# A change to a kernel

A Trainium2 kernel in raw Bass. Each change is traced through the code before it is run; then its result is given, and at the end why.

## The inputs

From the reference program:

~~~python
D_MODEL = 1024
BATCH = 1
SEQ = 256
DEPTH = 2
DEC_BATCH = 1
DEC_SEQ = 64
PAST_LEN = 512
CHUNK = 64
N_A_LAYERS = DEPTH // 2
N_B_LAYERS = DEPTH - N_A_LAYERS
N_DENSE = (DEPTH + 1) // 2
N_MOE = DEPTH // 2
GDN_HEADS = 8
GDN_DK = 128
GDN_DV = 128
GDN_QK_W = GDN_HEADS * GDN_DK
GDN_V_W = GDN_HEADS * GDN_DV
GDN_CONV_DIM = 2 * GDN_QK_W + GDN_V_W
GDN_IN_W = GDN_CONV_DIM + GDN_V_W + 2 * GDN_HEADS
CONV_W = 4
FOX_HEADS = 16
FOX_HEAD_DIM = D_MODEL // FOX_HEADS
FOX_W = FOX_HEADS * FOX_HEAD_DIM
KV_PROJ_W = 2 * FOX_W + FOX_HEADS
Q_BLOCK = 128
D_FF = 2816
N_EXPERTS = 8
TOP_K = 2
D_FF_EXPERT = 2816
NORM_EPS = 1e-6
kernel_name = "yoco_gdn_fox_stream_step"
~~~

The reference program's inputs, by name, type and shape:

~~~text
x_prompt: float32 [1, 256, 1024]
x_sample: float32 [1, 64, 1024]
c_prompt: float32 [1, 1024]
c_sample: float32 [1, 1024]
cache_k: float32 [1, 512, 16, 64]
cache_v: float32 [1, 512, 16, 64]
cache_logf: float32 [1, 512, 16]
state_delta: float32 [1, 1, 8, 128, 128]
state_conv: float32 [1, 1, 3, 3072]
ada_w: float32 [2, 1024, 6144]
ada_b: float32 [2, 6144]
pre_mix_g: float32 [2, 1024]
post_mix_g: float32 [2, 1024]
pre_ffn_g: float32 [2, 1024]
post_ffn_g: float32 [2, 1024]
gdn_w_in: float32 [1, 1024, 4112]
gdn_conv_w: float32 [1, 4, 3072]
gdn_a_log: float32 [1, 8]
gdn_dt_bias: float32 [1, 8]
gdn_o_gain: float32 [1, 128]
gdn_w_out: float32 [1, 1024, 1024]
kv_norm_g: float32 [1024]
kv_ada_w: float32 [1024, 2048]
kv_ada_b: float32 [2048]
kv_w: float32 [1024, 2064]
kv_b_f: float32 [16]
fox_w_q: float32 [1, 1024, 1024]
fox_w_o: float32 [1, 1024, 1024]
ffn_w_gate: float32 [1, 1024, 2816]
ffn_w_up: float32 [1, 1024, 2816]
ffn_w_down: float32 [1, 2816, 1024]
moe_router_w: float32 [1, 1024, 8]
moe_router_b: float32 [1, 8]
moe_w_gate: float32 [1, 8, 1024, 2816]
moe_w_up: float32 [1, 8, 1024, 2816]
moe_w_down: float32 [1, 8, 2816, 1024]
~~~

## The kernel

This version passes the check below. Parts that the changes do not touch are left out, as marked.

~~~python
import numpy as np
import concourse.bass as bass
import concourse.mybir as mybir
from concourse.alu_op_type import AluOpType as ALU
from contextlib import ExitStack
F32 = mybir.dt.float32
F32R = mybir.dt.float32r
I32 = mybir.dt.int32
U32 = mybir.dt.uint32
ACT = mybir.ActivationFunctionType
AX = mybir.AxisListType
P = 128
D = 1024
KT = D // P
TP, TS = 256, 64
T = TP + TS
STREAMS = ((0, TP), (TP, TS))
TOKEN_TILES = ((0, 128), (128, 128), (256, 64))
# ... lines 19 to 27 left out
NE = 8
# ... lines 29 to 34 left out
LOG_EXP = "natural_log_exp_and_others"
# ... lines 36 to 39 left out
    def __init__(self, sem):
        self.sem, self.n = sem, 0
    def take(self, count):
        before = self.n
        self.n += count
        return before
class Serial:
    def __init__(self, sem):
        self.sem, self.n = sem, 0
    def on(self, eng):
        def run(ins):
            ins.then_inc(self.sem, 1)
            self.n += 1
            eng.wait_ge(self.sem, self.n)
        return run
# ... lines 55 to 69 left out
EXPERT_SLABS = UP_SLABS + DOWN_SLABS
ROUND_SLABS = NE * EXPERT_SLABS
# ... lines 72 to 88 left out
    slabs, first = [], {}
# ... lines 90 to 121 left out
    def __init__(self, nc, ctx, i, o):
        self.nc, self.ctx, self.i, self.o = nc, ctx, i, o
        self.slabs, self.first = slab_list(i)
        self.next_hi = self.next_lo = 0
        self.split_limit = self.first["w_out"]
        self.ada_src = ada_slabs(i)
        sb = self.sb
        self.raw = sb("raw", [P, RAW, SLAB])
        self.x_flat, self.y_flat = sb("xT", [P, 3 * D]), sb("yT", [P, 3 * D])
        self.xT, self.yT = (t[:, 0:KT * T].rearrange("p (k n) -> p k n", k=KT) for t in (self.x_flat, self.y_flat))
        self.x_tok, self.y_tok = (t[:].rearrange("p (t n) -> p t n", t=3) for t in (self.x_flat, self.y_flat))
        self.ident = sb("ident", [P, P])
        self.eps = sb("eps", [P, 1])
        self.ones = sb("ones", [P, P])
        self.tri_incl = sb("tri_incl", [P, P])
        self.tri_strict = sb("tri_strict", [P, P])
        self.mod = sb("mod", [P, 2 * N_ADA + 2 * KT, 2])
        self.vec_b = sb("vec_b", [P, 89])
        self.coef = sb("coef", [P, KT, 2])
        self.wlf = sb("wlf", [P, KT, FH])
        self.w_router = sb("w_router", [P, KT, NE])
        self.b_router = sb("b_router", [P, NE])
        self.b_forget = sb("b_forget", [P, FH])
        self.ps = [ctx.enter_context(nc.psum_tensor(f"bank{b}", [P, 512], F32)) for b in range(8)]
        self.raw_full = [self.sem(f"raw_full{s}") for s in range(RAW)]
        self.raw_split = self.sem("raw_split")
        self.hi_ready = self.sem("hi_ready")
        self.split_read = self.sem("split_read")
        self.ada_full = [self.sem(f"ada_full{s}") for s in range(2 * SPL)]
        self.ada_read = self.sem("ada_read")
        self.ada_copied, self.ada_turned, self.ada_kept = self.sem("ada_copied"), self.sem("ada_turned"), self.sem("ada_kept")
        self.dve_chain = Serial(self.sem("dve_chain"))
        self.act_chain = Serial(self.sem("act_chain"))
        self.pool_chain = Serial(self.sem("pool_chain"))
        self.sig = {n: Signal(self.sem(f"mix_{n}")) for n in ("scaled", "added", "squared", "summed", "part", "logs", "root", "coef",
                                                              "times", "by_act", "by_dve", "hi", "lo", "crossed", "grown", "old", "turned", "copied")}
        self.rstd = self.x_flat[:, KT * T:KT * T + T]
        self.coef_next = sb("coef_next", [P, KT, 2])
        self.junk = self.x_flat[:, KT * T + T:KT * T + T + 1]
        self.stores = [self.sem("stores")]
        self.n_store = [0]
        self.late_in = self.sem("late_in")
        self.emptied, self.emptied_count = self.sem("emptied"), 0
        self.GAINS = {"pre_mix": 0, "post_mix": 16, "pre_ffn": 32, "post_ffn": 48, "kv": 64}
    def sb(self, name, shape, dt=F32):
        return self.ctx.enter_context(self.nc.sbuf_tensor(name, shape, dt))
    def sem(self, name):
        return self.ctx.enter_context(self.nc.semaphore(name))
# ... lines 170 to 287 left out
        conds, first, loads, late = [], [], [], []
# ... lines 289 to 316 left out
        for dst, name in ((k.a_log, "gdn_a_log"), (k.dt_bias, "gdn_dt_bias")):
# ... lines 318 to 322 left out
        for t, (t0, nt) in enumerate(TOKEN_TILES):
# ... lines 324 to 451 left out
    def __init__(self, k, gain, scale, shift, halves=True, residual=True):
        self.k, self.gain, self.scale, self.shift, self.hi, self.lo = k, gain, scale, shift, None, None
        self.residual, self.rstd = residual, k.rstd
        self.k_coef = k.coef_next if residual else k.coef
        take = {n: s.take for n, s in k.sig.items()}
        self.coef0, self.times0 = take["coef"](1), take["times"](KT // 2)
        self.by_act0, self.by_dve0 = take["by_act"](len(BY_ACT)), take["by_dve"](KT - len(BY_ACT))
        if halves:
            self.hi0, self.lo0 = take["hi"](KT), take["lo"](KT)
# ... lines 461 to 466 left out
        sig = self.k.sig
        if kt in BY_ACT:
# ... lines 469 to 472 left out
        k, sig = self.k, self.k.sig
        act.wait_ge(sig["times"].sem, self.times0 + kt // 2 + 1)
# ... lines 475 to 479 left out
        k, sig = self.k, self.k.sig
        dve.wait_ge(sig["times"].sem, self.times0 + kt // 2 + 1)
# ... lines 482 to 487 left out
        dve.tensor_tensor(two(self.k.yT, j), two(self.k.xT, j), rstd, ALU.mult).then_inc(self.k.sig["times"].sem, 1)
# ... lines 489 to 491 left out
        dve.tensor_tensor(self.k_coef[:], self.k_coef[:], self.gain.unsqueeze(2).to_broadcast([P, KT, 2]), ALU.mult).then_inc(k.sig["coef"].sem, 1)
    def early_act(self, act):
        act.wait_ge(self.k.sig["coef"].sem, self.coef0 + 1)
        for kt in BY_ACT:
# ... lines 496 to 500 left out
        dve.wait_ge(self.k.sig["coef"].sem, self.coef0 + 1)
        for kt in range(len(BY_ACT), KT):
            self.scale_dve(dve, kt)
    def act(self, act):
        k, sig = self.k, self.k.sig
        act.wait_ge(sig["coef"].sem, self.coef0 + 1)
        def high(kt):
            if self.hi is None:
                return
            if kt in BY_ACT:
                act.wait_ge(sig["by_act"].sem, self.by_act0 + BY_ACT.index(kt) + 1)
            else:
                act.wait_ge(sig["by_dve"].sem, self.by_dve0 + kt - len(BY_ACT) + 1)
            act.activation(self.hi[:, kt, :], k.yT[:, kt, :], ACT.Copy).then_inc(sig["hi"].sem, 1)
        self.scale_act(act, 0)
        high(0)
        for kt in range(1, KT):
            if kt in BY_ACT:
                self.scale_act(act, kt)
            if kt > 1:
                high(kt - 1)
        high(KT - 1)
    def dve(self, dve):
        k, sig = self.k, self.k.sig
        run = k.dve_chain.on(dve)
        def low(kt):
            if self.hi is not None:
                dve.wait_ge(sig["hi"].sem, self.hi0 + kt + 1)
                dve.tensor_tensor(self.lo[:, kt, :], k.yT[:, kt, :], self.hi[:, kt, :], ALU.subtract).then_inc(sig["lo"].sem, 1)
        self.times(dve, 0)
        run(add_residual(k, dve, run, slice(2, 4)))
        low(0)
        self.times(dve, 1)
        run(add_residual(k, dve, run, slice(4, 6)))
        low(1)
        self.times(dve, 2)
        low(2)
        run(add_residual(k, dve, run, slice(6, 8)))
        self.times(dve, 3)
        low(3)
        dve.wait_ge(sig["coef"].sem, self.coef0 + 1)
        for kt in range(len(BY_ACT), KT):
            self.scale_dve(dve, kt)
        for kt in range(4, KT):
            low(kt)
# ... lines 546 to 554 left out
    def __init__(self, k, src, hi, lo):
        self.k, self.src, self.hi, self.lo = k, src, hi, lo
        self.hi0, self.lo0 = k.sig["hi"].take(KT), k.sig["lo"].take(KT)
    def ready(self, pe, kt):
        pe.wait_ge(self.k.sig["lo"].sem, self.lo0 + kt + 1)
    def act(self, act):
        for kt in range(KT):
            act.activation(self.hi[:, kt, :], self.src[:, kt, :], ACT.Copy).then_inc(self.k.sig["hi"].sem, 1)
    def dve(self, dve):
        for kt in range(KT):
            dve.wait_ge(self.k.sig["hi"].sem, self.hi0 + kt + 1)
            dve.tensor_tensor(self.lo[:, kt, :], self.src[:, kt, :], self.hi[:, kt, :], ALU.subtract).then_inc(self.k.sig["lo"].sem, 1)
def mixed_phase(k, n0, n_slabs, n_k, x_hi, x_lo, gate, gain, sums, renewal, stored=False):
    nc, sig = k.nc, k.sig
# ... lines 569 to 571 left out
    take = {n: sig[n].take for n in sig}
    coef0, root0 = take["coef"](1), take["root"](2)
    squared0 = take["squared"](KT)
    summed0, crossed0, grown0, old0 = take["summed"](KT - 2), take["crossed"](KT + 1), take["grown"](KT - 1), take["old"](2 * KT - 1)
# ... lines 576 to 580 left out
        grown = (sums[:, 4, 0:T], sums[:, 5, 0:T])
# ... lines 582 to 596 left out
            dense_tiles(k, pe, n0, n_slabs, n_k, x_hi, x_lo, k.ps[0:6], bank_free, half_done=sig["part"].sem, last_slab=old_sums)
            pe.wait_ge(sig["summed"].sem, summed0 + KT - 2)
            pe.matmul(sum_bank, k.ones[:], y_sum, start=True, stop=False)
            pe.wait_ge(sig["squared"].sem, squared0 + KT)
            pe.matmul(sum_bank, k.ones[:], k.squares[:, (KT - 1) % 2, :], start=False, stop=True).then_inc(sig["part"].sem, 1)
            pe.wait_ge(sig["crossed"].sem, crossed0 + KT)
            pe.matmul(cross_bank, k.ones[:], cross_sum, start=True, stop=True)
            pe.wait_ge(sig["grown"].sem, grown0 + KT - 1)
            pe.matmul(grown_bank, k.ones[:], grown_sum, start=True, stop=True).then_inc(sig["part"].sem, 1)
# ... lines 606 to 610 left out
                    act.wait_ge(sig["part"].sem, part0 + 1)
# ... lines 612 to 614 left out
                    act.wait_ge(sig["summed"].sem, summed0 + t - 2)
                if t == 0:
                    act.wait_ge(sig["old"].sem, old0 + 2 * KT - 1)
                act.activation(y_sum if t == 0 else k.squares[:, t % 2, :], bank[:, 0:T], ACT.Square).then_inc(sig["squared"].sem, 1)
# ... lines 619 to 622 left out
                    act.wait_ge(sig["grown"].sem, grown0 + t - 2)
# ... lines 624 to 631 left out
            act.wait_ge(sig["coef"].sem, coef0 + 1)
# ... lines 633 to 640 left out
            act.wait_ge(sig["part"].sem, part0 + 2)
            run(act.activation(r_y, sum_bank, ACT.Ln, scale=1.0 / D, bias=k.eps[:]))
            act.activation(r_y, r_y, ACT.Exp, scale=-0.5).then_inc(sig["root"].sem, 1)
            act.wait_ge(sig["crossed"].sem, crossed0 + KT + 1)
            run(act.activation(k.rstd, cross, ACT.Ln, scale=1.0 / D, bias=k.eps[:]))
            act.activation(k.rstd, k.rstd, ACT.Exp, scale=-0.5).then_inc(sig["root"].sem, 1)
# ... lines 647 to 651 left out
                    dve.wait_ge(sig["squared"].sem, squared0 + t + 1)
                    if t >= 2:
                        dve.wait_ge(sig["summed"].sem, summed0 + t - 1)
                    dve.tensor_tensor(y_sum, y_sum, k.squares[:, t % 2, :], ALU.add).then_inc(sig["summed"].sem, 1)
                dve.wait_ge(emptied, emptied0 + 2 * t + 1)
                if t == 0:
                    dve.tensor_tensor(cross_sum, k.yT[:, t, :], k.xT[:, t, :], ALU.mult).then_inc(sig["crossed"].sem, 1)
                else:
                    dve.wait_ge(sig["crossed"].sem, crossed0 + t)
                    run(dve.tensor_tensor(cross, k.yT[:, t, :], k.xT[:, t, :], ALU.mult))
                    dve.tensor_tensor(cross_sum, cross_sum, cross, ALU.add).then_inc(sig["crossed"].sem, 1)
# ... lines 663 to 665 left out
                        dve.wait_ge(sig["grown"].sem, grown0 + t - 1)
                    dve.tensor_tensor(grown_sum, grown_sum, grown[t % 2], ALU.add).then_inc(sig["grown"].sem, 1)
# ... lines 668 to 717 left out
def conv_phase(k, h32, h_hi, h_lo, qkv, z_silu, last_rows, lnb, g):
# ... lines 719 to 723 left out
    with nc.sbuf_tensor("xp", [P, 4, T + 6], F32) as xp, nc.sbuf_tensor("conv_acc", [P, 2, T + 3], F32) as acc, \
# ... lines 725 to 810 left out
        def _(dve):
            def conv(t):
# ... lines 813 to 818 left out
                for tap in range(1, CONV):
                    dve.wait_ge(conv_step, 3 * t + tap)
                    ins = dve.scalar_tensor_tensor(a, x[:, tap:tap + T + 3], w[:, tap:tap + 1], a, ALU.mult, ALU.add)
# ... lines 822 to 861 left out
def unit_phase(k, qkv):
# ... lines 863 to 869 left out
    with nc.sbuf_tensor("unit_sq", [P, 4, 512], F32) as sq, nc.sbuf_tensor("unit_inv", [P, pieces, 512], F32) as inv, \
# ... lines 871 to 913 left out
        def sb(name, shape):
            return mem.enter_context(nc.sbuf_tensor(name, shape, F32))
        def sem(name):
            return mem.enter_context(nc.semaphore(name))
# ... lines 918 to 1078 left out
            def join(c):
                pe.wait_ge(join_ready, c + 1)
                pe.wait_ge(w_ready, len(steps))
                bank = by64((b[1], b[7])[c])
                for h in range(H):
                    last = pe.matmul(bank[lower, h, :], w[c][upper, h, :], inv[c][upper, h, HALF:P], start=True, stop=True)
                last.then_inc(join_done, 1)
# ... lines 1086 to 1400 left out
def gated_norm_phase(k, oT, z_silu, hi, lo, last_rows, row_out):
# ... lines 1402 to 1413 left out
    with nc.sbuf_tensor("o_sq", [P, 2, 512], F32) as sq, nc.sbuf_tensor("o_inv", [P, pieces, 512], F32) as inv, \
# ... lines 1415 to 1527 left out
def ffn_up_phase(k, h_hi, h_lo, a_hi, a_lo, renewal):
    nc, n0, n_slabs = k.nc, k.first["ffn_up"], FT
    with nc.sbuf_tensor("gate_silu", [P, 2, T], F32) as gs, nc.sbuf_tensor("ffn_a", [P, T], F32) as a_own, \
            nc.semaphore("gate_ready") as gate_ready, nc.semaphore("a_ready") as a_ready, \
            nc.semaphore("a_hi_ready") as hi_ready, nc.semaphore("a_lo_ready") as lo_ready, nc.Block() as block:
# ... lines 1533 to 1584 left out
def value_phase(k, h_hi, h_lo, h32, v_new, logf, past_logf, f_cols, neg_rows, past_k, k_past_t, caches_in, query):
# ... lines 1586 to 1588 left out
    with nc.sbuf_tensor("lf_t", [P, 3, FH], F32) as lt, \
            nc.semaphore("lf_done") as lf_done, nc.semaphore("lf_pre") as pre, nc.semaphore("lf_ln") as ln_ready, \
            nc.semaphore("lf_ready") as ready, nc.semaphore("sums_done") as sums_done, nc.semaphore("sums_kept") as sums_kept, \
# ... lines 1592 to 1611 left out
        def _(pe):
            def rows(out, tiles, j):
# ... lines 1614 to 1630 left out
            def sums(n):
# ... lines 1632 to 1742 left out
class KeyRows:
    def __init__(self, k, k_new, k_rows, v_new):
        self.k, self.k_new, self.k_rows, self.v_new = k, k_new, k_rows, v_new
        self.turned, self.copied = k.sig["turned"].sem, k.sig["copied"].sem
        self.turned0, self.copied0 = k.sig["turned"].take(6), k.sig["copied"].take(6)
    def pe(self, pe, n):
        t, half = divmod(n, 2)
        t0, nt = TOKEN_TILES[t]
# ... lines 1751 to 1755 left out
    def dve(self, dve, n):
        t, half = divmod(n, 2)
        nt = TOKEN_TILES[t][1]
        dve.wait_ge(self.turned, self.turned0 + n + 1)
        dve.tensor_copy(self.k_rows[0:nt, t, half * 512:(half + 1) * 512], self.k.ps[6 + n % 2][0:nt, :]).then_inc(self.copied, 1)
# ... lines 1761 to 1771 left out
def attention_phase(k, qT, k_new, k_past, v_new, v_past, caches_in, f_cols, neg_rows, mask, o_hi, o_lo, slots, cleared_in):
    nc = k.nc
    with ExitStack() as mem:
        def sb(name, shape):
            return mem.enter_context(nc.sbuf_tensor(name, shape, F32))
        def sem(name):
            return mem.enter_context(nc.semaphore(name))
# ... lines 1779 to 1787 left out
        rows = (slice(0, FD), slice(FD, P))
# ... lines 1789 to 1930 left out
class Caches:
    def __init__(self, k, past_k, past_logf, mask, v_new, caches_in):
        self.k, self.past_k, self.past_logf, self.mask, self.v_new, self.caches_in = k, past_k, past_logf, mask, v_new, caches_in
# ... lines 1934 to 1944 left out
ROUNDS = (T + P - 1) // P
SLOTS = ROUNDS * P
def turn_after(c):
    return 4 * (c + 1) + 1 if c < CH - 1 else UP_SLABS + 1
def moe_phase(k, mem, renewal, h32, h_tok, row, w, idx_f, idx, rounds, slots, scattered_in, y_in, final, gates_ready):
    nc, i = k.nc, k.i
    n0 = k.first["moe"]
    def sb(name, shape, dt=F32):
        return mem.enter_context(nc.sbuf_tensor(name, shape, dt))
    hg_hi, hg_lo = sb("hg_hi", [P, KT, 2 * P], F32R), sb("hg_lo", [P, KT, 2 * P], F32R)
    a_hi, a_lo = sb("act_hi", [P, FT, P], F32R), sb("act_lo", [P, FT, P], F32R)
# ... lines 1956 to 1961 stand in the diff
        silu_done, a_done, turned, a_hi_done, a_lo_done = (sem(n) for n in ("e_silu_done", "e_act_done", "e_turned", "e_hi", "e_lo"))
        x_turned, hg_hi_done, hg_lo_done, out_low, out_high, idx_ready = (sem(n) for n in (
            "x_turned", "hg_hi_done", "hg_lo_done", "out_low", "out_high", "idx_ready"))
        held = sem("held")
        x_in, out_sent = [sem(f"x_in{n}") for n in range(2)], [sem(f"out_sent{n}") for n in range(2)]
        logits, best, where, where_f = sb("logits", [P, 3, NE]), sb("best", [P, 3, 8]), sb("where", [P, 3, 8], U32), \
            sb("where_f", [P, 3, 8])
        picked, one, two, place = (sb(n, [P, 3, NE]) for n in ("picked", "one", "two", "place"))
        most, row_l, iota8, base8, row_f = sb("most", [1, 4]), sb("logit_rows", [NE, T]), sb("iota8", [P, NE]), sb("base8", [P, NE]), sb("row_f", [P, 3, 2])
        logits_done, shift, exp_ready, picked_ready, ranked = (sem(n) for n in (
# ... lines 1972 to 1977 stand in the diff
        lp = k.ps[7][:, 4 * NE:7 * NE].rearrange("p (t e) -> p t e", e=NE)
        counts = k.ps[5][0:1, 0:NE]
        rp = k.ps[7][:, 0:4 * NE].rearrange("p (t e) -> p t e", e=NE)
# ... lines 1981 to 1986 stand in the diff
        def first_round(r):
            return isinstance(r, int)
        def silus(r, e, c):
# ... lines 1990 to 2005 stand in the diff
            pool.iota(base8[:], pattern=[[SLOTS, NE]], base=0, channel_multiplier=0, allow_small_or_imprecise_dtypes=True)
            pool.iota(iota128, pattern=[[1, P]], base=0, channel_multiplier=0, allow_small_or_imprecise_dtypes=True)
            pool.iota(idx_f[:], pattern=[[SLOTS, NE]], base=0, channel_multiplier=1,
# ... lines 2009 to 2016 left out
            def hold(n):
                pool.tensor_tensor(spare[:, n:n + 1], k.eps[:], k.eps[:], ALU.add).then_inc(held, 1)
# ... lines 2019 to 2026 stand in the diff
                fetch(1)
                if first_round(r):
                    fetch(2)
                for e in range(NE):
                    if e + 2 < NE:
                        pool.wait_ge(x_turned, r * (2 * NE) + (2 * e + 2))
# ... lines 2033 to 2038 stand in the diff
                    pool.indirect_dma_start(slots[:, :], bass.IndirectOffsetOnAxis(ap=idx[:, e:e + 1], axis=0), out[:, e % 2, :],
# ... lines 2040 to 2058 stand in the diff
                    slot_n = (n0 + g) % RAW
# ... lines 2060 to 2066 stand in the diff
            def turn_tile(src, kt):
                half, q = divmod(kt, 4)
                for t, (t0, nt) in enumerate(TOKEN_TILES):
                    last = pe.transpose(k.ps[2 * t + half][0:nt, q * P:(q + 1) * P], src[:, kt, t0:t0 + nt], k.ident[:])
# ... lines 2071 to 2084 left out
            def turn_rows(src, n):
                t, half = divmod(n, 2)
                t0, nt = TOKEN_TILES[t]
# ... lines 2088 to 2106 left out
            for half in range(2):
                if half:
                    pe.wait_ge(rows_ready, 1)
                for q in range(4):
                    c = slice((4 * half + q) * P, (4 * half + q + 1) * P)
                    for t, (t0, nt) in enumerate(TOKEN_TILES):
                        last = pe.matmul(Y[half][:, q * P:(q + 1) * P], h_tok[0:nt, t, c], slot_of[0:nt, t, :], start=(t == 0), stop=(t == 2))
                last.then_inc(x_turned, 1)
# ... lines 2115 to 2125 stand in the diff
                    pe.wait_ge(a_lo_done, silus(r, e, c) - 1)
                for q in range(CHUNKS[c][1] // P):
                    last = pe.transpose(TB[c % 2][:, q * P:(q + 1) * P], a32[:, c % 2, q * P:(q + 1) * P], k.ident[:])
                last.then_inc(turned, 1)
            def run_round(r):
                def slab(e, j):
                    m = n0 + e * EXPERT_SLABS + j
                    pe.wait_ge(k.raw_split, r * ROUND_SLABS + (m + 1))
# ... lines 2134 to 2138 left out
                for e in range(NE):
                    h = slice((e % 2) * P, (e % 2 + 1) * P)
                    pe.wait_ge(hg_hi_done, r * (2 * NE) + (2 * e + 2))
                    pe.wait_ge(hg_lo_done, r * (2 * NE) + (2 * e + 2))
# ... lines 2143 to 2148 stand in the diff
                            pe.wait_ge((silu_done, a_done)[name == "moe_w_up"], silus(r, e, c))
                        w_hi, w_lo = slab(e, j)
                        for q in range(kts):
                            last = k.three(pe, bank[:, 0:n], hg_hi[:, k0 + q, h], hg_lo[:, k0 + q, h], w_hi[:, q, :],
                                           w_lo[:, q, :], start=(k0 + q == 0), stop=(k0 + q == KT - 1))
                        last.then_inc(k.split_read, 1)
                        if j in (5, 9, 13, 17, 21):
                            turn(r, e, j // 4 - 1)
                    for d in range(DOWN_SLABS):
                        if d == 0 and e:
                            pe.wait_ge(out_low, r * NE + e)
                            pe.wait_ge(out_high, r * NE + e)
# ... lines 2161 to 2168 left out
                        last.then_inc(k.split_read, 1)
                        if d == 1:
# ... lines 2171 to 2184 stand in the diff
                t, half = divmod(KEPT[m], 2)
                nt = TOKEN_TILES[t][1]
                act.wait_ge(tok_turned, turned0 + m + 1)
                act.activation(h_tok[0:nt, t, half * 512:(half + 1) * 512], k.ps[KEPT[m]][0:nt, :], ACT.Copy).then_inc(tok_kept, 1)
            def x_row(m):
# ... lines 2190 to 2192 left out
                act.activation(k.x_tok[0:nt, t, half * 512:(half + 1) * 512], k.ps[KEPT[m]][0:nt, :], ACT.Copy).then_inc(tok_kept, 1)
            renewal.act(act)
            act.wait_ge(logits_done, 1)
            act.activation(row_l[:], l_rows, ACT.Copy).then_inc(l_kept, 1)
# ... lines 2197 to 2220 left out
            def x_high(r, e, half):
                act.wait_ge(x_turned, r * (2 * NE) + (2 * e + half + 1))
                act.activation(hg_hi[:, 4 * half:4 * half + 4, e % 2 * P:(e % 2 + 1) * P], Y[half][:].rearrange("p (k n) -> p k n", k=4),
                               ACT.Copy).then_inc(hg_hi_done, 1)
            def work(r, e, j):
# ... lines 2226 to 2233 left out
                if j == EXPERT_SLABS - 1:
                    act.wait_ge(k.split_read, r * ROUND_SLABS + (n0 + (e + 1) * EXPERT_SLABS))
# ... lines 2236 to 2241 stand in the diff
                        split(r, g)
                for half in range(2):
                    x_high(r, 0, half)
                for g in range(ROUND_SLABS):
                    if g == 1 and first_round(r):
                        for m in range(3, 6):
# ... lines 2248 to 2257 stand in the diff
            renewal.dve(dve)
            run(dve.memset(logits[:], 0.0))
            run(dve.tensor_tensor(k.coef[:], k.mod_tiles(1, GT_F), k.gain("post_ffn", 1).unsqueeze(2).to_broadcast([P, KT, 2]),
                                  ALU.mult))
            dve.wait_ge(iota_ready, 1)
            dve.tensor_copy(idx[:], idx_f[:]).then_inc(idx_ready, 1)
# ... lines 2264 to 2297 left out
            dve.tensor_tensor(one[:], one[:], place[:], ALU.mult)
            run(dve.tensor_tensor(two[:], two[:], place[:], ALU.mult))
# ... lines 2300 to 2305 stand in the diff
                dve.wait_ge(k.hi_ready, r * ROUND_SLABS + (m + 1))
                dve.tensor_tensor(k.w_lo[:, m % SPL, :], k.raw[:, m % RAW, :], k.w_hi[:, m % SPL, :],
                                  ALU.subtract).then_inc(k.raw_split, 1)
            def x_low(r, e, half):
                h = slice(e % 2 * P, (e % 2 + 1) * P)
                dve.wait_ge(hg_hi_done, r * (2 * NE) + (2 * e + half + 1))
                dve.tensor_tensor(hg_lo[:, 4 * half:4 * half + 4, h], Y[half][:].rearrange("p (k n) -> p k n", k=4),
                                  hg_hi[:, 4 * half:4 * half + 4, h], ALU.subtract).then_inc(hg_lo_done, 1)
            def keep(r, e):
                dve.wait_ge(k.split_read, r * ROUND_SLABS + (n0 + (e + 1) * EXPERT_SLABS))
                if e >= 2:
                    dve.wait_ge(out_sent[e % 2], sent(r, e))
# ... lines 2318 to 2331 left out
            def work(r, e, j):
# ... lines 2333 to 2341 left out
                if j == EXPERT_SLABS - 1:
# ... lines 2343 to 2348 stand in the diff
                    x_low(r, 0, half)
# ... lines 2350 to 2401 stand in the diff
            sp.wait_ge(self.done, t + 1)
            k.store(sp, 0, k.o["y"][t // 2][0, t * P % TP:t * P % TP + nt, :], self.rows[0:nt, t, :])
        sp.wait_ge(k.stores[0], k.n_store[0])
def build(nc, i, o):
    ctx = ExitStack()
    with ctx:
# ... lines 2408 to 2414 left out
        k.vec_a = ada_mem.enter_context(nc.sbuf_tensor("vec_a", [P, 112], F32))
# ... lines 2416 to 2432 left out
        with ExitStack() as gdn:
            def sb(name, shape, dt=F32):
                return gdn.enter_context(nc.sbuf_tensor(name, shape, dt))
            z_silu = sb("z_silu", [P, H, T])
            last_rows = sb("last_rows", [P, QKV_T, 6])
            with nc.sbuf_tensor("qkv", [P, QKV_T, T], F32) as qkv, \
                    nc.sbuf_tensor("lnb", [P, GC], F32) as lnb, nc.sbuf_tensor("g", [P, GC], F32) as g:
# ... lines 2440 to 2469 left out
        slots = nc.dram_tensor("slot_rows_far", (NE * SLOTS, D), F32).ap()
        with ExitStack() as s:
            def sb(name, shape, dt=F32):
                return s.enter_context(nc.sbuf_tensor(name, shape, dt))
# ... lines 2474 to 2480 left out
            caches_in = s.enter_context(nc.semaphore("caches_in"))
# ... lines 2482 to 2485 left out
            copy_phase(k, k.first["w_q"], 4, [KT], h_hi, h_lo, k.yT, scale=FD ** -0.5, renewal=Halves(k, k.yT, h_hi, h_lo),
                       rows=KeyRows(k, k_new, past_k[:, 0:3, :], v_new))
# ... lines 2488 to 2495 left out
        with ExitStack() as s:
            def sb(name, shape, dt=F32):
                return s.enter_context(nc.sbuf_tensor(name, shape, dt))
            h_tok = sb("h_tok", [P, 3, D])
            row, w, idx_f, idx = sb("token_rows", [P, 3, 2], U32), sb("w", [P, 3, 2]), sb("slot_index", [P, NE]), sb("slot_rows_at", [P, NE], U32)
            rounds = sb("rounds", [1, 1], I32)
# ... lines 2502 to 2508 stand in the diff
    nc = bacc.Bacc("TRN2", target_bir_lowering=False, num_devices=1)
# ... lines 2510 to 2514 left out
~~~

## The check

Each version is built for the chip and then run in the instruction-level simulator with its race detector on. The run must end, and the outputs must be finite and agree with the reference within bounds. A version can fail by a data race, a semaphore race, a deadlock, NaN or inf, wrong values, a read of memory that it has not written, or a refusal by the build. The simulator fills memory that was never written with NaN and refuses most reads of bytes that still belong to an earlier tile.

## Change 1, to the kernel above

~~~diff
--- before.py
+++ after.py
@@ -1956,6 +1956,10 @@
     gs, a32 = sb("e_silu", [P, FF_CHUNK]), sb("e_act", [P, 2, FF_CHUNK])
     xg, out = sb("slot_rows", [P, 2, D]), sb("slot_out", [P, 2, D])
     spare = sb("spare", [P, 2 * NE + 3])
+    last_t, gate_rows = sb("last_by_slot", [P, T]), sb("gate_rows", [KT, 2, P])
+    hit, kept_w, last_w = sb("hit", [P, 3, 2]), sb("kept_w", [P, 3, 2]), sb("last_w", [P, 3, 2])
+    gate_far = nc.dram_tensor("gate_rows_far", (2, D), F32).ap()
+    LAST = NE - 1
     with ExitStack() as sems:
         def sem(name):
             return sems.enter_context(nc.semaphore(name))
@@ -1972,6 +1976,12 @@
             "logits_done", "top_shift", "top_exp", "picked_ready", "ranked"))
         iota_ready, tok_turned, tok_kept = (sem("iota_ready"), k.sig["turned"].sem, k.sig["copied"].sem)
         turned0, kept0 = k.sig["turned"].take(12), k.sig["copied"].take(12)
+        last_ready, last_ready0 = k.sig["grown"].sem, k.sig["grown"].take(1)
+        side_turned, side_turned0 = k.sig["part"].sem, k.sig["part"].take(1)
+        side_kept, side_kept0 = k.sig["crossed"].sem, k.sig["crossed"].take(2)
+        gates_out, gates_in = sem("gates_out"), gates_ready
+        scaled, scaled0, added, added0 = k.sig["scaled"].sem, final.scaled0, k.sig["added"].sem, final.whole0
+        told, told0 = final.told, final.told0
         rows_ready, l_kept, one_hot = (sem(n) for n in ("rows_ready", "logit_rows_kept", "one_hot_ready"))
         block = sems.enter_context(nc.Block())
         l_rows = k.ps[6][0:NE, 0:T]
@@ -1981,6 +1991,8 @@
         both = ((slice(0, 2), P), (slice(2, 3), TS))
         slot_of = out[:, 0, 0:3 * P].rearrange("p (t n) -> p t n", t=3)
         iota128 = out[:, 1, 0:P]
+        last_of = out[:, 1, P:4 * P].rearrange("p (t n) -> p t n", t=3)
+        gate = xg
         G, TB, DB, Y = k.ps[0:2], k.ps[2:4], k.ps[4:6], k.ps[6:8]
         def full_count(r, g):
             return r * (ROUND_SLABS // RAW * 16) + k.full_count(n0 + g)
@@ -1990,16 +2002,13 @@
             return r * (NE * CH) + (e * CH + c)
         def sent(r, e):
             return r * (NE // 2 * 16) + e // 2 * 16
-        def each_round(eng, run_round):
-            if run_round is not None:
-                run_round(0)
+        def n_rounds_on(eng):
             eng.wait_ge(rows_ready, 1)
             return eng.value_load(rounds[0:1, 0:1], min_val=1, max_val=ROUNDS)
         def more_rounds(eng, n_rounds, run_round):
             with eng.Fori(1, ROUNDS) as r:
                 with eng.If(r < n_rounds):
                     run_round(r)
-            return n_rounds
         @block.gpsimd
         def _(pool):
             pool.iota(iota8[:], pattern=[[1, NE]], base=0, channel_multiplier=0, allow_small_or_imprecise_dtypes=True)
@@ -2019,8 +2028,16 @@
             def fetch(e):
                 pool.indirect_dma_start(xg[:, e % 2, :], None, slots[:, :], bass.IndirectOffsetOnAxis(ap=idx[:, e:e + 1], axis=0)).then_inc(
                     x_in[e % 2], 16)
+            def bring(r):
+                hold(2 * NE)
+                for t, (t0, nt) in enumerate(TOKEN_TILES):
+                    for c, dst in enumerate((k.y_tok, h_tok)):
+                        pool.indirect_dma_start(dst[0:nt, t, :], None, slots[:, :],
+                                                bass.IndirectOffsetOnAxis(ap=row[0:nt, t, c:c + 1], axis=0)).then_inc(y_in[t], 16)
             def run_round(r):
                 pool.wait_ge(idx_ready, r + 1)
+                if not first_round(r):
+                    pool.wait_ge(gates_in, r * 32)
                 hold(0)
                 if not first_round(r):
                     fetch(0)
@@ -2033,6 +2050,11 @@
                         hold(1 + e)
                         if e or not first_round(r):
                             fetch(e + 2)
+                    if e == LAST and first_round(r):
+                        pool.wait_ge(out_sent[0], sent(r, NE))
+                        pool.wait_ge(out_sent[1], sent(r, LAST))
+                        pool.wait_ge(k.split_read, n0 + LAST * EXPERT_SLABS + BRING_AT)
+                        bring(r)
                     pool.wait_ge(out_low, r * NE + (e + 1))
                     pool.wait_ge(out_high, r * NE + (e + 1))
                     hold(NE + e)
@@ -2040,19 +2062,27 @@
                                             None).then_inc(out_sent[e % 2], 16)
                 for b in range(2):
                     pool.wait_ge(out_sent[b], sent(r, NE))
-                hold(2 * NE)
-                for t, (t0, nt) in enumerate(TOKEN_TILES):
-                    for c, dst in enumerate((k.y_tok, h_tok)):
-                        pool.indirect_dma_start(dst[0:nt, t, :], None, slots[:, :],
-                                                bass.IndirectOffsetOnAxis(ap=row[0:nt, t, c:c + 1], axis=0)).then_inc(y_in[t], 16)
+                if not first_round(r):
+                    bring(r)
                 for t in range(3):
                     pool.wait_ge(y_in[t], r * 32 + 32)
                 pool.wait_ge(held, r * (2 * NE) + 2 * NE)
-            more_rounds(pool, each_round(pool, run_round), run_round)
+            run_round(0)
+            more_rounds(pool, n_rounds_on(pool), run_round)
         @block.sync
         def _(sp):
+            def bring_gates(r):
+                sp.wait_ge(x_turned, r * (2 * NE) + 2 * NE)
+                for s in range(2):
+                    sp.dma_start(gate[:, s, :], gate_far[s].partition_broadcast(P)).then_inc(gates_in, 16)
             for g in range(RAW, ROUND_SLABS):
                 k.load(sp, n0 + g)
+                if g == EXPERT_SLABS:
+                    sp.wait_ge(side_kept, side_kept0 + 2)
+                    for s in range(2):
+                        sp.dma_start(gate_far[s].rearrange("(k p) -> k p", p=P), gate_rows[:, s, :]).then_inc(gates_out, 16)
+            sp.wait_ge(gates_out, 32)
+            bring_gates(0)
             def again(r):
                 for g in range(ROUND_SLABS):
                     e, j = divmod(g, EXPERT_SLABS)
@@ -2060,7 +2090,8 @@
                     sp.wait_ge(k.raw_split, r * ROUND_SLABS + (n0 + g - RAW + 1))
                     for words, cols, kts, src in moe_parts(i, e, j):
                         sp.dma_start(k.slab_view(k.raw, slot_n, words, cols, kts, cols), src).then_inc(k.raw_full[slot_n], 16)
-            more_rounds(sp, each_round(sp, None), again)
+                bring_gates(r)
+            more_rounds(sp, n_rounds_on(sp), again)
             final.sp(sp)
         @block.tensor
         def _(pe):
@@ -2115,11 +2146,20 @@
             for m in range(3, 6):
                 turn_rows(k.xT, KEPT[m]).then_inc(tok_turned, 1)
             def turn_x(r, e, half):
+                if first_round(r) and e == 1:
+                    pe.wait_ge(side_kept, side_kept0 + half + 1)
                 if half == 0:
                     pe.wait_ge(x_in[e % 2], r * (NE // 2 * 16) + (e // 2 * 16 + 16 * (e % 2)))
                 for q in range(4):
                     last = pe.transpose(Y[half][:, q * P:(q + 1) * P], xg[:, e % 2, (4 * half + q) * P:(4 * half + q + 1) * P], k.ident[:])
                 last.then_inc(x_turned, 1)
+            def turn_side():
+                pe.wait_ge(last_ready, last_ready0 + 1)
+                for s in range(2):
+                    pe.transpose(Y[0][0:KT, s * P:(s + 1) * P], k.coef[:, :, s], k.ident[:])
+                for t, (t0, nt) in enumerate(TOKEN_TILES):
+                    last = pe.transpose(Y[1][:, t0:t0 + nt], last_of[0:nt, t, :], k.ident[0:nt, 0:nt])
+                last.then_inc(side_turned, 1)
             def turn(r, e, c):
                 pe.wait_ge(a_done, silus(r, e, c) + 1)
                 if e or c >= 2:
@@ -2143,6 +2183,8 @@
                     for j in range(UP_SLABS):
                         c, name, k0, kts, _, n = UP[j]
                         bank = G[name == "moe_w_up"]
+                        if first_round(r) and e == 0 and j == SIDE_AT:
+                            turn_side()
                         if first_round(r) and e == 0 and j == 2:
                             pe.wait_ge(tok_kept, kept0 + 12)
                         if k0 == 0 and (e or c):
@@ -2171,14 +2213,18 @@
                             turn(r, e, CH - 1)
                         if e < NE - 1 and d in (2, 4):
                             turn_x(r, e + 1, d // 2 - 1)
-                for s in range(2):
-                    for kt in range(KT):
-                        last = pe.matmul((G + TB)[2 * s + kt // 4][:, (kt % 4) * P:(kt % 4 + 1) * P],
-                                         k.coef[:, kt, s:s + 1].to_broadcast([P, P]), k.ident[:], start=True, stop=True)
-                last.then_inc(gates_ready, 1)
-                pe.wait_ge(out_low, r * NE + NE)
-                pe.wait_ge(out_high, r * NE + NE)
-            more_rounds(pe, each_round(pe, run_round), run_round)
+                for t, (t0, nt) in enumerate(TOKEN_TILES):
+                    for n in range(2):
+                        c = slice(512 * n, 512 * n + 512)
+                        bank = (G, TB, Y)[t][n][0:nt, :]
+                        if t == 0:
+                            pe.wait_ge((out_low, out_high)[n], r * NE + NE)
+                        if t == 2:
+                            pe.wait_ge(added, added0 + r * 3 + 3)
+                            pe.matmul(bank, k.ident[0:nt, 0:nt], k.y_tok[0:nt, t, c], start=True, stop=False)
+                        pe.matmul(bank, last_t[:, t0:t0 + nt], out[:, LAST % 2, c], start=(t < 2), stop=True).then_inc(told, 1)
+            run_round(0)
+            more_rounds(pe, n_rounds_on(pe), run_round)
         @block.scalar
         def _(act):
             def high(m):
@@ -2236,6 +2282,14 @@
                     if e >= 2:
                         act.wait_ge(out_sent[e % 2], sent(r, e))
                     act.activation(out[:, e % 2, 0:512], DB[0][:], ACT.Copy).then_inc(out_low, 1)
+            def scale(r, t, by):
+                nt = TOKEN_TILES[t][1]
+                act.wait_ge(y_in[t], r * 32 + 32)
+                act.activation(k.y_tok[0:nt, t, :], k.y_tok[0:nt, t, :], ACT.Copy, scale=by[0:nt, t, 0:1]).then_inc(scaled, 1)
+            def keep_side():
+                act.wait_ge(side_turned, side_turned0 + 1)
+                act.activation(gate_rows[:], Y[0][0:KT, 0:2 * P].rearrange("p (s n) -> p s n", s=2), ACT.Copy).then_inc(side_kept, 1)
+                act.activation(last_t[:], Y[1][:, 0:T], ACT.Copy).then_inc(side_kept, 1)
             def run_round(r):
                 if not first_round(r):
                     for g in range(AHEAD):
@@ -2248,10 +2302,23 @@
                             x_row(m)
                     if g:
                         work(r, *divmod(g - 1, EXPERT_SLABS))
+                    if first_round(r) and g == SIDE_AT + 1:
+                        keep_side()
+                    if first_round(r) and g - ROUND_SLABS in SCALE_AT:
+                        scale(r, SCALE_AT.index(g - ROUND_SLABS), kept_w)
                     if g + AHEAD < ROUND_SLABS:
                         split(r, g + AHEAD)
+                act.preload_act_table_set(LOG_EXP)
+                if first_round(r):
+                    n_rounds = n_rounds_on(act)
                 work(r, NE - 1, EXPERT_SLABS - 1)
-            final.act(act, more_rounds(act, each_round(act, run_round), run_round))
+                if first_round(r):
+                    return n_rounds
+                for t in range(3):
+                    scale(r, t, w)
+            n_rounds = run_round(0)
+            more_rounds(act, n_rounds, run_round)
+            final.act(act)
         @block.vector
         def _(dve):
             run = k.dve_chain.on(dve)
@@ -2300,6 +2367,23 @@
             dve.tensor_reduce(row_f[:, :, 0:1], one[:], AX.X, ALU.add)
             run(dve.tensor_reduce(row_f[:, :, 1:2], two[:], AX.X, ALU.add))
             dve.tensor_copy(row[:], row_f[:]).then_inc(rows_ready, 1)
+            def last_expert():
+                first = float(LAST * SLOTS) - 0.5
+                run(dve.tensor_scalar(hit[:], row_f[:], first + P, None, ALU.is_gt))
+                run(dve.scalar_tensor_tensor(hit[:], row_f[:], first, hit[:], ALU.is_gt, ALU.subtract))
+                run(dve.tensor_tensor(hit[:], hit[:], w[:], ALU.mult))
+                dve.tensor_tensor(kept_w[:], w[:], hit[:], ALU.subtract)
+                dve.tensor_reduce(last_w[:, :, 0:1], hit[:], AX.X, ALU.add)
+                run(dve.tensor_scalar(last_w[:, :, 1:2], place[:, :, LAST:NE], float(-LAST * SLOTS), None, ALU.add))
+                for t, (t0, nt) in enumerate(TOKEN_TILES):
+                    last = dve.tensor_scalar(last_of[0:nt, t, :], iota128[0:nt], last_w[0:nt, t, 1:2], last_w[0:nt, t, 0:1],
+                                             ALU.is_equal, ALU.mult)
+                last.then_inc(last_ready, 1)
+            def join(r, t, by):
+                nt = TOKEN_TILES[t][1]
+                dve.wait_ge(scaled, scaled0 + r * 3 + t + 1)
+                dve.scalar_tensor_tensor(k.y_tok[0:nt, t, :], h_tok[0:nt, t, :], by[0:nt, t, 1:2], k.y_tok[0:nt, t, :], ALU.mult,
+                                         ALU.add).then_inc(added, 1)
             def split(r, g):
                 m = n0 + g
                 dve.wait_ge(k.raw_full[m % RAW], full_count(r, g))
@@ -2343,6 +2427,11 @@
                     keep(r, e)
             def run_round(r):
                 if not first_round(r):
+                    for b in range(2):
+                        dve.wait_ge(out_sent[b], sent(r, 0))
+                    dve.tensor_scalar(idx[:], idx[:], float(P), None, ALU.add).then_inc(idx_ready, 1)
+                    dve.wait_ge(told, told0 + r * 6)
+                    dve.memset(last_t[:], 0.0)
                     for g in range(AHEAD):
                         split(r, g)
                 for half in range(2):
@@ -2350,52 +2439,87 @@
                 for g in range(ROUND_SLABS):
                     if g:
                         work(r, *divmod(g - 1, EXPERT_SLABS))
+                    if first_round(r) and g == 3:
+                        last_expert()
+                    if first_round(r) and g - 1 - ROUND_SLABS in SCALE_AT:
+                        join(r, SCALE_AT.index(g - 1 - ROUND_SLABS), kept_w)
                     if g + AHEAD < ROUND_SLABS:
                         split(r, g + AHEAD)
+                if first_round(r):
+                    run(dve.memset(final.sums, 0.0))
+                    dve.wait_ge(gates_in, 32)
+                    n_rounds = n_rounds_on(dve)
                 work(r, NE - 1, EXPERT_SLABS - 1)
-                for b in range(2):
-                    dve.wait_ge(out_sent[b], sent(r, NE))
-                dve.tensor_scalar(idx[:], idx[:], float(P), None, ALU.add).then_inc(idx_ready, 1)
-            final.dve(dve, more_rounds(dve, each_round(dve, run_round), run_round), gates_ready)
+                if first_round(r):
+                    return n_rounds
+                for t in range(3):
+                    join(r, t, w)
+                dve.wait_ge(gates_in, r * 32 + 32)
+                dve.wait_ge(told, told0 + r * 6 + 6)
+            n_rounds = run_round(0)
+            more_rounds(dve, n_rounds, run_round)
+            final.dve(dve, gate, (G, TB, Y))
+BRING_AT = 20
+SCALE_AT = (-6, -5, -4)
+SIDE_AT = 10
 class Final:
-    def __init__(self, k, h_tok, w, y_in, done):
-        self.k, self.h_tok, self.w, self.y_in, self.done = k, h_tok, w, y_in, done
+    def __init__(self, k, done):
+        self.k, self.done = k, done
         self.sums = k.wlf[:, 1, 0:4]
-        self.scaled0, self.whole0, self.root0 = (k.sig[n].take(c) for n, c in (("scaled", 3), ("added", 3), ("root", 1)))
+        self.scaled0, self.whole0, self.root0 = (k.sig[n].take(c) for n, c in (("scaled", 3), ("added", 3), ("root", 3)))
+        self.told, self.told0 = k.sig["squared"].sem, k.sig["squared"].take(6)
+        self.summed, self.summed0 = k.sig["summed"].sem, k.sig["summed"].take(2)
+        self.gated, self.gated0 = k.sig["times"].sem, k.sig["times"].take(3)
         self.junk = k.raw[:, 0:2, :].rearrange("p a n -> p (a n)")[:, 0:3 * D].rearrange("p (t n) -> p t n", t=3)
         self.rows = k.raw[:, 2:4, :].rearrange("p a n -> p (a n)")[:, 0:3 * D].rearrange("p (t n) -> p t n", t=3)
-    def act(self, act, n_rounds):
-        k, sums = self.k, self.sums
+    def act(self, act):
+        k, sums, root = self.k, self.sums, self.k.sig["root"].sem
         run = k.act_chain.on(act)
-        act.preload_act_table_set(LOG_EXP)
-        for t, (t0, nt) in enumerate(TOKEN_TILES):
-            act.wait_ge(self.y_in[t], n_rounds * 32)
-            act.activation(k.y_tok[0:nt, t, :], k.y_tok[0:nt, t, :], ACT.Copy, scale=self.w[0:nt, t, 0:1]).then_inc(k.sig["scaled"].sem, 1)
-        for t, (t0, nt) in enumerate(TOKEN_TILES):
-            act.wait_ge(k.sig["added"].sem, self.whole0 + t + 1)
-            last = act.activation(self.junk[0:nt, t, :], k.y_tok[0:nt, t, :], ACT.Square, accum_out=sums[0:nt, t:t + 1])
+        def inverse(t):
+            nt = TOKEN_TILES[t][1]
+            run(act.activation(sums[0:nt, t:t + 1], sums[0:nt, t:t + 1], ACT.Ln, scale=1.0 / D, bias=k.eps[0:nt]))
+            act.activation(sums[0:nt, t:t + 1], sums[0:nt, t:t + 1], ACT.Exp, scale=-0.5).then_inc(root, 1)
+        for t in range(2):
+            act.wait_ge(self.summed, self.summed0 + t + 1)
+            run(act.activation(self.junk[:, t, :], k.y_tok[:, t, :], ACT.Square, accum_out=sums[:, t:t + 1]))
+            inverse(t)
+        nt = TOKEN_TILES[2][1]
+        act.wait_ge(self.told, self.told0 + 6)
+        for n in range(2):
+            last = act.activation(self.junk[0:nt, 2, n * 512:(n + 1) * 512], k.ps[6 + n][0:nt, :], ACT.Square, accum_out=sums[0:nt, 2 + n:3 + n])
         run(last)
-        run(act.activation(sums[:, 0:3], sums[:, 0:3], ACT.Ln, scale=1.0 / D, bias=k.eps[:]))
-        act.activation(sums[:, 0:3], sums[:, 0:3], ACT.Exp, scale=-0.5).then_inc(k.sig["root"].sem, 1)
-    def dve(self, dve, n_rounds, gates_ready):
+        run(act.activation(sums[0:nt, 2:3], sums[0:nt, 3:4], ACT.Identity, bias=sums[0:nt, 2:3]))
+        inverse(2)
+    def dve(self, dve, gate, banks):
         k, sums, rows = self.k, self.sums, self.rows
-        run = k.dve_chain.on(dve)
-        run(dve.memset(sums, 0.0))
-        for t, (t0, nt) in enumerate(TOKEN_TILES):
-            dve.wait_ge(k.sig["scaled"].sem, self.scaled0 + t + 1)
-            dve.scalar_tensor_tensor(k.y_tok[0:nt, t, :], self.h_tok[0:nt, t, :], self.w[0:nt, t, 1:2], k.y_tok[0:nt, t, :], ALU.mult,
-                                     ALU.add).then_inc(k.sig["added"].sem, 1)
-        dve.wait_ge(gates_ready, n_rounds * 1)
-        for t, (t0, nt) in enumerate(TOKEN_TILES):
-            dve.wait_ge(k.sig["added"].sem, self.whole0 + t + 1)
+        def whole(t):
             for n in range(2):
                 c = slice(n * 512, (n + 1) * 512)
-                last = dve.tensor_tensor(rows[0:nt, t, c], k.y_tok[0:nt, t, c], k.ps[2 * (t // 2) + n][0:nt, :], ALU.mult)
-        run(last)
-        dve.wait_ge(k.sig["root"].sem, self.root0 + 1)
-        for t, (t0, nt) in enumerate(TOKEN_TILES):
+                dve.wait_ge(self.told, self.told0 + 2 * t + n + 1)
+                last = dve.tensor_tensor(k.y_tok[:, t, c], k.y_tok[:, t, c], banks[t][n][:], ALU.add)
+            last.then_inc(self.summed, 1)
+        def gated(t):
+            dve.wait_ge(self.summed, self.summed0 + t + 1)
+            dve.tensor_tensor(rows[:, t, :], k.y_tok[:, t, :], gate[:, 0, :], ALU.mult).then_inc(self.gated, 1)
+        def row(t):
+            nt = TOKEN_TILES[t][1]
+            dve.wait_ge(k.sig["root"].sem, self.root0 + t + 1)
+            dve.wait_ge(self.gated, self.gated0 + t + 1)
             dve.scalar_tensor_tensor(rows[0:nt, t, :], rows[0:nt, t, :], sums[0:nt, t:t + 1], k.x_tok[0:nt, t, :], ALU.mult,
                                      ALU.add).then_inc(self.done, 1)
+        whole(0)
+        gated(0)
+        whole(1)
+        row(0)
+        gated(1)
+        nt = TOKEN_TILES[2][1]
+        dve.wait_ge(self.told, self.told0 + 6)
+        for n in range(2):
+            c = slice(n * 512, (n + 1) * 512)
+            last = dve.tensor_tensor(rows[0:nt, 2, c], banks[2][n][0:nt, :], gate[0:nt, 1, c], ALU.mult)
+        last.then_inc(self.gated, 1)
+        row(1)
+        row(2)
     def sp(self, sp):
         k = self.k
         for t, (t0, nt) in enumerate(TOKEN_TILES):
@@ -2502,7 +2626,7 @@
             scattered_in, y_in = s.enter_context(nc.semaphore("scattered_in")), [s.enter_context(nc.semaphore(f"y_in{t}")) for t in range(3)]
             k.x_tok, k.y_tok = k.y_tok, k.x_tok
             moe_phase(k, s, to_router, k.yT, h_tok, row, w, idx_f, idx, rounds, slots, scattered_in, y_in,
-                         Final(k, h_tok, w, y_in, s.enter_context(nc.semaphore("y_done"))), s.enter_context(nc.semaphore("gates_ready")))
+                         Final(k, s.enter_context(nc.semaphore("y_done"))), s.enter_context(nc.semaphore("gates_ready")))
 def kernel(**inputs):
     import concourse.bacc as bacc
     from concourse.bass_utils import run_bass_kernel_spmd
~~~

### Trace

1. The hunks in order.
   - Buffers: `last_t`, `gate_rows`, `hit`, `kept_w`, `last_w` and DRAM `gate_far` are added.
   - Semaphores: ranges of `grown`, `part`, `crossed` are reused; `gates_out` is new; `gates_in` is the old `gates_ready`.
   - Aliases: `last_of` is `out[:, 1, P:4P]`; `gate` is `xg`.
   - Rounds: `each_round` becomes `n_rounds_on`.
   - Pool: `bring` moves into expert 7 of round 0, with a wait on `gates_in` before later fetches.
   - SP: stores `gate_rows`, then broadcasts into `gate`.
   - PE: `turn_side` (banks 6, 7) and six `told` outputs in banks 0–3, 6, 7.
   - ACT: `scale`, `keep_side`, earlier table preload.
   - DVE: `last_expert`, `join`, index update moved to round start.
   - `Final` is rewritten around `told`, `summed`, `gated`, `root`.

2. Does the hit mask pick the right slots? SLOTS = 3·128 = 384, so `first` = 7·384 − 0.5 = 2687.5. The first compare marks rows above 2815.5, the second subtracts that from rows above 2687.5, leaving 2688..2815. `kept_w` is then zero exactly there, and `last_of` carries the weight at `place − 2688`. An unassigned token has `last_w[...,0]` = 0. The arithmetic holds. `last_w` and `kept_w` lack a `run` of their own, but the next `run(dve.tensor_scalar(last_w[:, :, 1:2]...` waits on a later op of the strict FIFO DVE. The lines that write `w`, including partitions 64–127 of tile 2, are left out.

3. Is `last_of` alive from DVE to PE? It is written at g = 3 and read by `turn_side` at e = 0, j = 10 after `last_ready0 + 1`. The next writer of `out[:, 1]` is expert 1's output, after its last `split_read`, later in PE order. `iota128` lives in the same untouched row.

4. Are banks 6 and 7 free at j = 10? PE has passed `hg_hi_done` and `hg_lo_done` of 2 for e = 0, and `tok_kept, kept0 + 12` at j = 2. ACT empties bank 6 then bank 7, and `turn_x(0, 1, half)` waits `side_kept0 + half + 1`. Banks match halves. T = 320 columns fit 512; the coefficient transpose is [128, 8] to [8, 128], and the last is [nt, 128] to [128, nt] with `ident[0:nt, 0:nt]`.

5. Can SP stall the loads? It waits for `side_kept0 + 2` at g = EXPERT_SLABS, after issuing that load. ACT reaches `keep_side` at g = 11, needing only early slabs of expert 0. No cycle. The two stores total 32, waited in full before the broadcast reads `gate_far`.

6. Does `gate` overwrite live `xg`? SP waits `x_turned` ≥ 16 in round 0, which is all eight experts turned; the last fetch is e = 7, awaited through `x_in`. In round r, Pool waits `gates_in ≥ r*32` before fetching again, and DVE waits r·32 + 32. Ordered.

7. Pool in round 0, e = 7: `out_sent[0]` ≥ 64 (e = 0, 2, 4, 6), `out_sent[1]` ≥ 48 (e = 1, 3, 5), then 20 slabs of expert 7. Holds per round: 1 + 6 + 8 + 1 = 16, matching `2 * NE`. Could expert 7's scatter overwrite slot rows while `bring` still gathers? Pool waits only `out_low` and `out_high` of 8 first. ACT increments `out_low` in the last `work`, after `scale` for g = ROUND_SLABS − 6, −5, −4 waited `y_in[t]` = 32 for all three tiles. The scatter follows the gathers. Rows read too early carry kept weight zero in a single round; with more rounds they are gathered again.

8. Could zero weight meet NaN in the `last_t` matmul? It sums `out[:, 1]` over all 128 slots, so an unwritten slot row would poison every token. `attention_phase` receives `slots` and `cleared_in`, which points to clearing, but the clearing lines are left out. In later rounds `last_t` is zeroed after `told0 + r * 6`; PE reads it after that round's `out_high`, a later DVE instruction.

9. `told`: G, TB and Y outputs follow `out_low`/`out_high`. `turn` has waited on `a_done`, and the down matmuls consume the turned tiles, so the older contents are spent. For t = 2 PE waits `added0 + r*3 + 3`, writes the identity product with start, then accumulates with start False: one group per bank. Operands are SBUF, outputs [nt, 512], one bank each. `k.y_tok[0:64, 2]` is joined by then.

10. DVE `whole(0)` reads `y_tok` that DVE `join` wrote without waiting on `added`. Is that a same-engine hazard? The Trainium skill's Vector page says the DRAIN alone does not make a read safe, so a semaphore is needed. In round 0 `run(dve.memset(final.sums, 0.0))` lies after the joins and waits for a later op on that FIFO. In later rounds `told0 + r*6 + 6` follows PE's wait on `added`. Closed.

11. Counts when rounds exceed one: ACT's `told0 + 6` would already be met, but ACT first waits `summed0 + 2`, which DVE posts after its full wait on the last round's `told`. Correct. `idx` is advanced at round start after `out_sent` ≥ r·64, and Pool waits `idx_ready` r + 1.

12. `Final`: `gated` waits `summed`, `row` waits `root` and `gated`, each a full RAW wait. ACT `run(last)` precedes the Identity sum of columns 2 and 3. `sums` is zeroed before `summed`. `rows` and `junk` use different raw slots, after the last splits.

13. Banks 6 and 7 at the end: ACT runs `ACT.Square` on `k.ps[6 + n]` and DVE multiplies `banks[2][n]`, both after `told0 + 6`. Is there an order between them? DVE has waited only `root0 + 1`; `row(1)` comes after its bank reads. ACT waits `summed0 + 2` only. Nothing orders the two reads. The Trainium skill's PSUM page says two engines on one bank and quadrant at once collide, reads included. After `whole(1)`, by the skill's rates, ACT does a 1024-element Square, Ln and Exp (roughly 1.7 µs), then bank 6, then bank 7; DVE does `row(0)` and `gated(1)` (roughly 2.4 µs), then bank 6. DVE trails by about one bank, so overlap is possible but not evident. No bytes are written, so values do not depend on the order; the fault counts only if the detector treats two unordered reads of a bank as a conflict.

14. Ranking: the unordered ACT and DVE reads of banks 6 and 7 are the sole open defect, possible rather than certain. Next come the unseen initialisation of `w` and clearing of `slots`. The moved gather, the riskiest write overlap, is closed by ACT's `act.wait_ge(y_in[t], r * 32 + 32)` before its final `out_low`. New SBUF is about 2.4 KiB per partition and the total cannot be formed. The forecast is a pass, with a PSUM bank conflict as the main alternative.

Verdict before the run: it passes the check (chance of passing: 62 in 100).

### Result

The version failed with a data race.

~~~text
PsumBankConflict: PSUM bank conflict (core 0): Activation READ(bank6) and the earlier DVE READ(bank6) both use PSUM bank 6, partitions 0-31, and nothing orders them: the earlier instruction is DVE instruction #1228 and engine Activation is only synchronized with DVE instructions through #1225.
Prior Instruction I-26763 : DVE TensorTensor wait:S[mix_squared]>=45 out=[dt.float32@raw_set+6144:[[12288, 64], [1, 512]]] in=[dt.float32@bank6_set:[[512, 64], [1, 512]], dt.float32@slot_rows_set+1024:[[2048, 64], [1, 512]]] op=AluOpType.mult 
Current Instruction I-23568 : ACT Activation wait:S[mix_squared]>=45 out=[dt.float32@raw_set+2048:[[12288, 64], [1, 512]], dt.float32@wlf_set+18:[[128, 64], [1, 1]]] in=[dt.float32@bank6_set:[[512, 64], [1, 512]], 0, 1, 0] func=ActivationFunctionType.Square 
~~~

## Trying a fix

Step 13 found it: ACT's Square and DVE's multiply (#1228) both read bank6 after squared>=45, which is `told0 + 6`; ACT knows DVE only through #1225, `whole(1)`. DVE must wait for the third `root`, posted after ACT's reads of banks 6 and 7.

~~~diff
--- before.py
+++ after.py
@@ -2515,4 +2515,5 @@
         nt = TOKEN_TILES[2][1]
         dve.wait_ge(self.told, self.told0 + 6)
+        dve.wait_ge(k.sig["root"].sem, self.root0 + 3)
         for n in range(2):
             c = slice(n * 512, (n + 1) * 512)
~~~

The third `root` increment comes from `inverse(2)`, behind both Squares and `run(last)`, so DVE's reads of banks 6 and 7 follow ACT's. No cycle arises: ACT needs only `summed0 + 2`, posted by `whole(1)` earlier, and PE's `told`. The range of three is already taken and no space is added. `row(1)` now also waits, harmlessly for order. A fault in the last rows or wrong values, hidden so far, is the remaining risk. Chance of passing: 88 in 100.

The patched version passed the check.

The run confirms that ordering ACT's reads before DVE's ends the conflict; the patched version was not run on a chip. It cures the fault with more order than needed. "DVE must wait for the third `root`" is too strong: a wait for the increment that `run(last)` already puts on the second Square would do. DVE's two products now also wait for the Identity, Ln and Exp, and `row(1)` is held behind them, which gives up that overlap.

## Why change 1 failed

The rule that decides the case stands on the Trainium skill's PSUM page: two engines may not access one bank and quadrant at once, reads included. A common wait on PE's count orders each reader after the writes and neither reader against the other.

Before the change, `Final.act` squared `k.y_tok` in SBUF, and of the two only `Final.dve` read PSUM, so no such pair existed.

A chip is exposed too: by that page, overlapping reads raise `PSUM_COLLISION` and mostly return wrong data. Whether these two overlap on silicon was not tried.

The trace in hindsight. Step 13 found the exact pair and wrote "Nothing orders the two reads", then discounted it. Two assumptions were unchecked. "No bytes are written, so values do not depend on the order" is false on a chip: the page that the step had just cited says that colliding readers mostly get wrong data. And the fault was made conditional on the detector, without settling whether the data races that fail the check include two unordered reads of one PSUM bank; the result shows that they do.

The timing estimate was beside the point, because no estimate orders two engines. It also ignored that both engines wait for the same `told0 + 6`, so a late PE could release them together.

Step 14 therefore ranked a missing order, present on every schedule, as "possible rather than certain".

To carry over. When a change lets ScalarE and VectorE both read one bank and quadrant of PSUM, the same bytes or not, look for an order through semaphores between the two readers: a shared wait on the producer orders neither against the other, and two unordered reads there are a conflict.
